# A change to a kernel

A Trainium2 kernel in raw Bass. Each change is traced through the code before it is run; then its result is given, and at the end why.

## The inputs

From the reference program:

~~~python
D_MODEL = 1024
BATCH = 1
SEQ = 1024
DEPTH = 1
DEC_BATCH = 1
DEC_SEQ = 1024
PAST_LEN = 128
HEAD_DIM = 64
HEADS_PER_GROUP = 4
ATTN_PATTERNS = ((128, 1), (512, 4), (2048, 16))
N_ATTN_HEADS = HEADS_PER_GROUP * len(ATTN_PATTERNS)
ATTN_WIDTH = N_ATTN_HEADS * HEAD_DIM
ATTN_OUT_WIDTH = HEADS_PER_GROUP * HEAD_DIM
ROPE_DIM = HEAD_DIM // 4
ROPE_THETA = 500000.0
POOL_WINDOWS = (2, 4, 8, 16)
POOL_WIDTH = D_MODEL // 2
POOL_GROUP = POOL_WIDTH // len(POOL_WINDOWS)
IN_WIDTH = POOL_WIDTH + 3 * ATTN_WIDTH
D_FF = -(-8 * D_MODEL // (3 * 256)) * 256
BLOCK_Q = 64
NORM_EPS = 1e-6
kernel_name = "gated_pool_dilated_attn_encoder"
_drawn_inputs = setup_inputs
def setup_inputs(seed: int = 0) -> dict:
    key = jax.random.key(seed)
    ks = jax.random.split(key, 18)
    f32 = jnp.float32
    def dense(k, shape, fan_in):
        return jax.random.normal(k, shape, f32) * (fan_in ** -0.5)
    def gain(k, shape):
        return 1.0 + 0.05 * jax.random.normal(k, shape, f32)
    return {
        "x_prompt": jax.random.normal(ks[0], (BATCH, SEQ, D_MODEL), f32),
        "x_sample": jax.random.normal(ks[1], (DEC_BATCH, DEC_SEQ, D_MODEL), f32),
        "norm_mix": gain(ks[2], (DEPTH, D_MODEL)),
        "w_in": dense(ks[3], (DEPTH, D_MODEL, IN_WIDTH), D_MODEL),
        "pool_maps": dense(ks[4], (DEPTH, len(POOL_WINDOWS), POOL_GROUP, POOL_GROUP), POOL_GROUP),
        "pool_scale": gain(ks[5], (DEPTH, POOL_WIDTH)),
        "w_up_pool": dense(ks[6], (DEPTH, POOL_WIDTH, D_MODEL), POOL_WIDTH),
        "w_up_attn": dense(ks[7], (DEPTH, ATTN_OUT_WIDTH, D_MODEL), ATTN_OUT_WIDTH),
        "w_gate": dense(ks[8], (DEPTH, D_MODEL, 2 * D_MODEL), D_MODEL),
        "b_gate": 0.02 * jax.random.normal(ks[9], (DEPTH, 2 * D_MODEL), f32),
        "w_out": dense(ks[10], (DEPTH, D_MODEL, D_MODEL), D_MODEL),
        "norm_ffn": gain(ks[11], (DEPTH, D_MODEL)),
        "w_ffn_gate": dense(ks[12], (DEPTH, D_MODEL, D_FF), D_MODEL),
        "w_ffn_up": dense(ks[13], (DEPTH, D_MODEL, D_FF), D_MODEL),
        "w_ffn_down": dense(ks[14], (DEPTH, D_FF, D_MODEL), D_FF),
        "norm_final": gain(ks[15], (D_MODEL,)),
    }
def setup_inputs(seed=0):
    import zlib
    import numpy as np
    out = dict(_drawn_inputs(seed))
    spreads = {}
    factors = {'b_gate': 8.0}
    for name, (base, spread) in spreads.items():
        noise = np.random.default_rng([zlib.crc32(name.encode()), seed]).standard_normal(out[name].shape)
        drawn = base * np.exp(spread * noise) if base else spread * noise
        out[name] = __import__('jax').numpy.asarray(drawn.astype(out[name].dtype))
    for name, factor in factors.items():
        out[name] = (out[name] * factor).astype(out[name].dtype)
    return out
~~~

## The kernel

This version passes the check below. Parts that the changes do not touch are left out, as marked.

~~~python
from contextlib import ExitStack
import numpy as np
import concourse.bass as bass
from concourse import mybir
F32 = mybir.dt.float32
F32R = mybir.dt.float32r
ALU = mybir.AluOpType
ACT = mybir.ActivationFunctionType
AX_X = mybir.AxisListType.X
P = 128
SEQS, T, D = 2, 1024, 1024
KD = D // P
TT = T // P
H2 = 512
HEAD, HPG, GROUPS = 64, 4, 3
# ... lines 16 to 42 left out
DOWN = (("A11", 0, True, ((0, 0),)), ("S1", 1, True, ((1, 1),)), ("S2", 0, False, ((0, 1),)),
        ("S4", 1, False, ((0, 1),)), ("S3", 0, False, ((1, 0), (1, 1))), ("A12", 1, True, ((0, 0),)),
        ("A22", 0, True, ((1, 0),)))
OUT_ADDS = 2 * TT
ADDED_BY = [OUT_ADDS + 4 * sum(len(p[3]) for p in DOWN[:o]) for o in range(len(DOWN) + 1)]
# ... lines 48 to 51 left out
FINAL = ((4, 6, 0, 2, 5, 7, 1, 3), (0, 2, 4, 6, 1, 3, 5, 7))
# ... lines 53 to 115 left out
IN_FRONT = 9
FIRST_PARTS = ([(part, p) for p in range(4) for part in ("A11", "A12")]
               + [("S2", 0), ("A22", 0), ("S2", 1), ("S2", 3), ("S2", 2)] + [("S1", p) for p in range(4)]
               + [("S3", p) for p in (0, 1, 3, 2)] + [("A22", p) for p in (1, 2, 3)] + [("S4", p) for p in range(4)])
FIRST_BANKS = (0, 1, 6, 2, 3, 4, 5, 7, 1, 2, 3, 4, 5, 7, 2, 3, 4, 7, 5, 4, 2, 7, 5, 4, 7, 5, 4, 7)
PARTS_AT = (FIRST_PARTS, [(part, p) for p in range(4) for part in TR_ORDER])
PART_AT = [{key: f for f, key in enumerate(parts)} for parts in PARTS_AT]
TILES_AT = [{key: n for n, key in enumerate(keys)} for keys in ([(p, e) for e in range(2) for p in range(4)],
                                                              [(p, e) for p in range(4) for e in range(2)])]
def place(s, m):
    return m if s or m >= len(OPENING) else PLACE[m]
def placed(s, k):
    return k if s or k >= len(OPENING) else OPENING[k]
def mix_count(s, part, p):
    c = ("S1", "S2", "S3", "S4").index(part)
    if s:
        return 4 * p + c + 1
    return (2 * p + 1, 2 * p + 2, 7 + p, 10 + p)[c]
def tr_bank(s, n):
    return TR_BANK[n] if s else FIRST_BANKS[n]
EARLY = {1: (0,)}
# ... lines 137 to 142 stand in the diff
LEAD = 3
def slot_of(s, m):
    if m < FRONT:
        return (2, 3, 1, 0)[place(s, m) % RING]
    return RING if m == FRONT else (1, 0, 2, 3)[(m - FRONT - 1) % RING]
PER_SEQ = {
    "ssx_ready": 8, "stdx_ready": 8, "ss_ready": 16, "std_ready": 16, "xn_ready": 16, "mix_made": 11, "tr_full": 28, "shi_ready": 28, "s_ready": 28,
    "fill_full": 16, "a21_ready": 5, "sum_made": 20, "hi2_ready": 31, "pure_ready": 21, "low_ready": 10,
    "t_made": PAIR_SUMS + 4 * KC, "thi_ready": N_OPS, "t_ready": N_OPS, "prod_done": N_OPS,
    "p1_copied": N_PAIRS, "sums_done": 5 * N_PAIRS,
    "rope_read": 24, "qk_ready": 24, "c11_copied": N_VP + N_SPILL, "vt_full": 12, "vst_ready": 12,
    "s_full": N_DUOS, "masked": 2 * N_DUOS, "far_zero": 4, "negmax_ready": N_DUOS, "p_ready": N_DUOS, "pt_full": N_DUOS,
    "pt_ready": N_DUOS, "o_full": N_QUADS, "o_ready": N_QUADS,
    "pooled_ready": 8, "mix_hi_ready": 4,
    "mixed_ready": 4, "diff_ready": 1, "weight_ready": 1, "coef_ready": 1, "coef_hi": 1, "coef_split": 1, "sel_ready": 1, "cT_zero": 1, "cT_full": 1, "cT_ready": 1,
    "ct_full": 12, "ct_read": 12, "two_merged": 4, "merged": 2,
    "mhi_ready": 2, "mT_ready": 2,
    "wu_hi_ready": 2 * TT, "wu_ready": 2 * TT, "up_full": 4 * TT, "sig_ready": 2 * TT, "a_read": 2 * TT, "b_read": 2 * TT,
    "y_sum": TT, "yhi_ready": TT, "y_ready": TT, "wo_hi_ready": N_WO, "wo_ready": N_WO, "wo_used": 21,
    "out_full": OUT_ADDS, "x_added": OUT_ADDS + 32,
    "silu_done": 2 * FF_PAIRS, "ff_done": 2 * FF_PAIRS, "ff_mixed": 2 * FF_PAIRS,
    "dhi_ready": 7 * KC, "d_ready": 7 * KC, "down_full": 21, "fin_ready": TT,
# ... lines 165 to 170 left out
DMA_SEMS.update({f"tiles_stored{q}": 2 for q in range(4)})
# ... lines 172 to 182 left out
def due(name, s, n):
    step = 16 if name in DMA_SEMS else 1
    return (s * PER_SEQ[name] + n) * step
# ... lines 186 to 209 left out
class Chain:
    def __init__(self, eng, sem):
        self.eng, self.sem, self.n = eng, sem, 0
    def link(self, ins):
        self.n += 1
        ins.then_inc(self.sem, 1)
        self.eng.wait_ge(self.sem, self.n)
def encoder(nc, x, w_in, maps, w_up_pool, w_up_attn, w_gate, w_out, w_fg, w_fu, w_fd,
# ... lines 218 to 220 left out
    with ctx:
        def sem(name):
            return ctx.enter_context(nc.semaphore(name))
# ... lines 224 to 228 left out
        XR = 4 * SP_
        WR = XR + 32768
# ... lines 231 to 233 left out
        X = at("X", XR, [TT, D])
# ... lines 235 to 237 left out
        xb = [[[at(f"xb{s}_{p}_{e}", o, [D]) for e, o in enumerate(os)] for p, os in enumerate(xb_at[s])] for s in range(SEQS)]
# ... lines 239 to 242 left out
        mixed1 = [[[at(f"mixed1_{s}_{p}_{c}", o, [4, P]) for c, o in enumerate(os)] for p, os in enumerate(mixed_at[s])]
                  for s in range(SEQS)]
        gain1 = [at(f"gain1_{s}", (EX + 8192, S3_ + 24576)[s], [D]) for s in range(SEQS)]
        squares1 = [at(f"squares1_{s}", (XR + 4096, S3_ + 20480)[s], [D]) for s in range(SEQS)]
# ... lines 247 to 269 left out
        upp = [at(f"upp{r}", WX + 4096 * r, [D]) for r in range(2)]
        folded = at("folded", WX + 8192, [D])
# ... lines 272 to 285 left out
        Y = at("Y", 0, [4, 7, D], F32R)
        wo_raw = [at(f"wo_raw{r}", o, [D]) for r, o in enumerate((WX, WX + 4096, EX + 4096))]
        wo_at = (WX + 8192, WR + 24576, WR + 8192)
        wo_hi = [at(f"wo_hi{r}", o, [D], F32R) for r, o in enumerate(wo_at)]
        wo_lo = [at(f"wo_lo{r}", o + 4096, [D], F32R) for r, o in enumerate(wo_at)]
        xn2 = [at(f"xn2_{p}", WR + 16384 * (1 - p % 2), [2, D]) for p in range(4)]
# ... lines 292 to 296 left out
        gain2, squares2 = at("gain2", SR, [D]), at("squares2", S3_, [D])
        squares2_last = at("squares2_last", WR + 4096, [D])
        act_f = [at(f"act_f{r}", WR + 8192 * r, [2, 2, H2]) for r in range(2)]
        comb = [at(f"comb{c}", WR + 32768 + 2048 * c, [H2]) for c in range(2)]
        r_at = [[S2_, S2_ + 2048, WX + 16384, WX + 18432, SR, SR + 2048, SR + 4096] + [WR + 2048 * n for n in range(4)],
                [4096 + 2048 * k for k in range(KC)], [4096 + 22528 + 2048 * k for k in range(KC)]]
        R = [[at(f"R{r}_{k}", o, [H2]) for k, o in enumerate(r_at[r])] for r in range(3)]
        d_raw = [at(f"d_raw{r}", WX + 2048 * r, [H2]) for r in range(4)]
        d_at = (WR + 8192, WR + 12288, WX + 8192, WX + 12288)
        d_hi = [at(f"d_hi{r}", o, [H2], F32R) for r, o in enumerate(d_at)]
        d_lo = [at(f"d_lo{r}", o + 2048, [H2], F32R) for r, o in enumerate(d_at)]
        g_fin, squares3 = at("g_fin", WR + 32768, [D]), at("squares3", S3_ + 16384, [D])
        g_odd, squares4 = at("g_odd", WR, [D]), at("squares4", WR + 4096, [D])
        off = [SR + 6144]
        def small(name, shape):
            n = int(np.prod(shape)) * 4
            o = off[0]
            off[0] = o + (n + 31) // 32 * 32
            return at(name, o, shape)
        ident_sb = small("ident_sb", [P])
        p_scale, b_g, edge_sb = small("p_scale", [4]), small("b_g", [16]), small("edge_sb", [4, 16])
# ... lines 318 to 326 stand in the diff
        upp_in = [sem(f"upp_in{r}") for r in range(2)]
        sems = {name: sem(name) for name in PER_SEQ}
        (ssx_ready, stdx_ready, ss_ready, std_ready, xn_ready, mix_made, tr_full, shi_ready, s_ready,
         fill_full, a21_ready, sum_made, hi2_ready, pure_ready, low_ready, t_made, thi_ready, t_ready, prod_done,
         p1_copied, sums_done, rope_read, qk_ready, vt_full, vst_ready, s_full, masked, far_zero,
         negmax_ready, p_ready, pt_full, pt_ready, o_full, o_ready, pooled_ready,
         mix_hi_ready, mixed_ready, diff_ready, weight_ready, coef_ready, coef_hi, coef_split, sel_ready, cT_zero, cT_full,
         cT_ready, ct_full, ct_read, two_merged, merged, mhi_ready,
         mT_ready, wu_hi_ready, wu_ready, up_full, sig_ready, a_read, b_read, y_sum, yhi_ready, y_ready, wo_hi_ready,
         wo_ready, wo_used, out_full, x_added, silu_done, ff_done, ff_mixed, dhi_ready, d_ready, down_full, fin_ready,
         wraw_half, tab_in, godd_in, mask_in, gmix_in, gffn_in, gfin_in, uh_in, mix_stored, xr_in, st_in) = (
            sems[name] for name in PER_SEQ if not name[-1].isdigit() and name != "c11_copied")
        c11_copied = sems["c11_copied"]
        (wraw_in, qk_stored, qa_in, va_in, gst_stored, ot_in, o_stored, st_stored, wu_in, gl_in, ff_stored, a12_stored) = (
            [sems[f"{name}{r}"] for r in range(2)] for name in (
                "wraw_in", "qk_stored", "qa_in", "va_in", "gst_stored", "ot_in", "o_stored", "st_stored", "wu_in", "gl_in",
                "ff_stored", "a12_stored"))
        wo_in = [sems[f"wo_in{r}"] for r in range(3)]
        xl_in, xh_in, tiles_stored, ml_in, r_in, d_in = (
            [sems[f"{name}{r}"] for r in range(4)]
            for name in ("xl_in", "xh_in", "tiles_stored", "ml_in", "r_in", "d_in"))
# ... lines 348 to 362 left out
        def parts_of(xs):
            return [a[:, c * H2:(c + 1) * H2].rearrange("p (k c) -> p k c", c=P) for a in xs for c in range(2)]
        def natural(a, g):
            return a.rearrange("p (i r) -> p r i", r=DIL[g])
        def by_residue(p, h):
            return oT[p].rearrange("p (r i) -> p r i", r=DIL[p // 2])[:, :, half(h, DIL[p // 2])]
        def half(h, parts=1):
            return slice(h * H2 // parts, (h + 1) * H2 // parts)
        def quarter_at(p, part, j):
            if p:
                i = QUARTERS.index(part)
                return ps[:, 4 + i, :].rearrange("p (k c) -> p k c", c=P), slice(0, 4), FILLS.index((p, i)) + 1
            c = 256 * (part[2] == "2")
            b = 7 if part[1] == "2" else 6
            return (ps[:, b, c:c + 256].rearrange("p (k c) -> p k c", c=P), slice(2 * j, 2 * j + 2),
                    2 * j + (1 if b == 7 else 2))
        x_t = x.rearrange("s (t p) d -> s t p d", p=P)
        out_t = out.rearrange("s (t p) d -> s t p d", p=P)
        block = ctx.enter_context(nc.Block())
        @block.sync
        def _(sp):
# ... lines 384 to 389 left out
            def pair_columns(n):
# ... lines 391 to 398 left out
                if n < FF0:
                    j = n - SPILL0 - 2
                    return (w_gate_c, P * j), (w_gate_c, D + P * j)
# ... lines 402 to 409 left out
            def store_out(s, n):
                sp.wait_ge(fin_ready, due("fin_ready", s, n + 1))
                sp.dma_start(out_t[s, FINAL[s][n]], X[:, FINAL[s][n], :]).then_inc(tiles_stored[n // 2], 16)
# ... lines 413 to 429 left out
            def last_tokens(s):
                if s:
# ... lines 432 to 437 left out
                    sp.wait_ge(tiles_stored[0], due("tiles_stored0", s, 0))
# ... lines 439 to 452 left out
            def store_v(s, g, c):
                h, j = RESULTS[c]
                sp.wait_ge(vst_ready, due("vst_ready", s, 4 * g + c + 1))
                sp.dma_start(v_rows[g, half(h), P * j:P * j + P].rearrange("(b p) c -> p b c", p=P), vst[c][:, :, :]
                             ).then_inc(v_stored[g], 16)
            def store_spill(s, n, c):
# ... lines 459 to 463 left out
                sp.dma_start(sp_rows[2 * (n - SPILL0) + j][:, half(h)], gst[c % 2][:, :]).then_inc(gst_stored[c % 2], 16)
# ... lines 465 to 472 left out
            def load_v(s, p):
                g, c = p // 2, slice(P * (p % 2), P * (p % 2 + 1))
# ... lines 475 to 501 left out
            def load_channels(s, e):
# ... lines 503 to 510 left out
                dst, src = (Uh[:, 8:8 + H2 + 8], slice(0, H2 + 8)) if h == 0 else (Uh[:, 0:8 + H2], slice(H2 - 8, T))
                sp.dma_start(dst, sp_rows[g][:, src]).then_inc(uh_in, 16)
            def store_mix(s, e):
                g, h = POOL_JOBS[e]
                sp.wait_ge(pooled_ready, due("pooled_ready", s, e + 1))
                sp.dma_start(mix_rows[g][:, half(h)], Uh[:, 8:8 + H2]).then_inc(mix_stored, 16)
# ... lines 517 to 538 left out
            def load_up(s, j):
# ... lines 540 to 543 left out
                c = slice(P * j, P * j + P)
# ... lines 545 to 558 left out
            def store_part(i, part, src, stored):
                sp.dma_start(d_rows[PARTS.index(part), i], src).then_inc(stored, 16)
# ... lines 561 to 575 left out
            def load_rows(s, m):
# ... lines 577 to 592 left out
                sp.dma_start(R[r][k][:, :], w_fd_r[c * KC + k][:, half(j)]).then_inc(r_in[q % 4], 16)
            def load_part(s, m):
# ... lines 595 to 598 left out
                sp.dma_start(d_raw[r][:, :], d_rows[PARTS.index(DOWN[o][0]), k]).then_inc(d_in[r], 16)
            for s in range(SEQS):
# ... lines 601 to 606 left out
                for m in range(FRONT):
# ... lines 608 to 613 left out
                    if o == 0 and (1 if s else 2) <= n < FF0 - 1:
                        sp.wait_ge(t_ready, due("t_ready", s, place(s, 7 * n - 1) + 1))
                        if s and n == 1:
                            sp.wait_ge(fin_ready, due("fin_ready", s, 0))
# ... lines 618 to 624 left out
                    if n >= SPILL0 and o in (3, 5, 6):
                        store_spill(s, n, (3, 5, 6).index(o))
# ... lines 627 to 686 left out
                for op in range(4, N_WO):
                    if op < 8:
                        for t in (2 * op - 8, 2 * op - 7):
                            sp.dma_start(X[:, t, :], x_t[s, t]).then_inc(xr_in, 16)
                    load_out(s, op)
                for h in range(2):
                    sp.wait_ge(wo_ready, due("wo_ready", s, N_WO - 2 + h))
                    for j, (w, c) in enumerate(pair_columns(FF0)):
                        rows = slice(4 * h, 4 * h + 4)
                        sp.dma_start(wraw_of(s, FF0)[:, rows, j, :], w[:, rows, c:c + P]
                                     ).then_inc(wraw_in[FF0 % 2] if h else wraw_half, 16)
                sp.wait_ge(x_added, due("x_added", s, OUT_ADDS))
# ... lines 699 to 701 left out
                    for n in (FF0 + 2 * i + 2, FF0 + 2 * i + 3):
                        sp.wait_ge(t_ready, due("t_ready", s, 7 * (n - 1)))
                        load_pair(s, n)
                    store_diagonal(s, i)
                    store_a12(s, i)
                    store_sums(s, i)
                sp.wait_ge(ff_stored[0], due("ff_stored0", s, 30))
                sp.wait_ge(ff_stored[1], due("ff_stored1", s, 30))
                for m in range(N_PROD, N_OPS):
                    load_rows(s, m)
                    load_part(s, m)
                    if m == N_PROD + 3:
                        store_diagonal(s, steps - 1)
                    if m == N_PROD + 4:
                        store_a12(s, steps - 1)
                    if m == N_PROD + 5:
                        store_sums(s, steps - 1, range(2))
                    if m == N_PROD + 6:
                        store_sums(s, steps - 1, range(2, 4))
                    if m == N_PROD + 3 * KC and s + 1 < SEQS:
# ... lines 722 to 729 stand in the diff
                return parts_of([xb[s][p][0], xb[s][p][1]]), [a[:, :, :] for a in mixed1[s][p]]
            def mix_s1(s, p):
                (_, _, a21, a22), (s1, _, _, _) = quarters_and_sums(s, p)
                pool.wait_ge(xn_ready, due("xn_ready", s, TILES_AT[s][p, 1] + 1))
                if s and p == 2:
                    pool.wait_ge(tr_full, due("tr_full", s, 7))
                nc.gpsimd.tensor_tensor(s1, a21, a22, ALU.add).then_inc(mix_made, 1)
            def mix_s2(s, p):
                (a11, _, _, _), (s1, s2, _, _) = quarters_and_sums(s, p)
                pool.wait_ge(mix_made, due("mix_made", s, mix_count(s, "S1", p)))
                nc.gpsimd.tensor_tensor(s2, s1, a11, ALU.subtract).then_inc(mix_made, 1)
            def mix_s3(s, p):
                (a11, _, a21, _), (_, _, s3, _) = quarters_and_sums(s, p)
                nc.gpsimd.tensor_tensor(s3, a11, a21, ALU.subtract).then_inc(mix_made, 1)
            def mix_s4(s, p):
                (_, a12, _, _), (_, s2, _, s4) = quarters_and_sums(s, p)
                pool.wait_ge(mix_made, due("mix_made", s, mix_count(s, "S2", p)))
                nc.gpsimd.tensor_tensor(s4, a12, s2, ALU.subtract).then_inc(mix_made, 1)
            def sum_low(s, p, parts=SUM_PARTS):
                for part in parts:
                    n = PARTS.index(part)
                    pool.wait_ge(hi2_ready, due("hi2_ready", s, HI2[part, p][-1]))
                    nc.gpsimd.tensor_tensor(S[:, p, n, 1, :, :], mixed2[p][MADE.index(part)][:, :, :],
# ... lines 753 to 774 left out
            def merge_sum(s, q, h):
                i = 2 * q + h
                pool.wait_ge(ct_read, due("ct_read", s, 3 * i + 2))
                total = natural(mT[q][:, half(h)], 1)
# ... lines 779 to 855 left out
            def up_low(s, j):
# ... lines 857 to 859 left out
                for a, rows in enumerate((slice(0, 4), slice(4, 6))):
# ... lines 861 to 870 left out
            for s in range(SEQS):
# ... lines 872 to 925 left out
                for m in range(N_PROD, N_OPS):
                    o, k = divmod(m - N_PROD, KC)
                    low_part(s, m, rows_of(o, k))
                    for i in range(len(SUMS_AT) if s + 1 < SEQS else 0):
# ... lines 930 to 937 left out
        def _(pe):
# ... lines 939 to 948 left out
            def part_transposes(s, fs):
                made = {"S1": 1, "S2": 2, "S3": 3, "S4": 4}
                for f in fs:
# ... lines 952 to 955 left out
                    src = {"A11": low[:, 0:H2], "A12": low[:, H2:D], "A22": high[:, H2:D]}
# ... lines 957 to 998 left out
            def scores(s, duo):
                first = PAIR_BANKS[duo % 2]
                for unit in (2 * duo, 2 * duo + 1):
# ... lines 1002 to 1008 left out
                    for h in range(2):
                        if unit % 2 == 0:
                            bank_read(first + h)
                        rows = slice(HEAD * h, HEAD * h + HEAD)
# ... lines 1013 to 1032 left out
            def prob_v(s, q):
# ... lines 1034 to 1038 left out
                for duo in (2 * q, 2 * q + 1):
                    pT, c0 = probT[duo % 2], 2 * P * (duo % 2)
                    for us in ((slice(0, 2),) if g == 1 else (slice(0, 1), slice(1, 2))):
                        tiles = window(g, (2 * duo + us.start) % TT)[2]
                        for c, v in enumerate(tiles):
                            length = v_tokens(g)[v][1]
                            for h in range(2):
                                rows = slice(HEAD * h, HEAD * h + HEAD)
# ... lines 1047 to 1071 left out
            def fold_maps(g):
# ... lines 1073 to 1078 left out
                for h in range(2):
                    ins = nc.tensor.matmul(ps[:, 6 + h, :], mapsT[:, g, :], upp[g % 2][:, half(h)], start=True, stop=True)
# ... lines 1081 to 1090 left out
            def spread_coefficients(s, f):
# ... lines 1092 to 1097 left out
                nc.tensor.matmul(ps[:, b, :], sel[:, 2 * g + q, :, :].rearrange("r h e -> r (h e)"), coefT[:, half(h)],
# ... lines 1099 to 1194 left out
            def up_products(s, j, a):
# ... lines 1196 to 1198 left out
                for h in range(2):
# ... lines 1200 to 1203 left out
                    for k, hl in enumerate(rows):
# ... lines 1205 to 1207 left out
                        ins = three(ps[:, b, :], w, [x[:, half(h)] for x in hl], k == 0, k == len(rows) - 1)
                    ins.then_inc(up_full, 1)
                    last[b] = (("a_read", "b_read")[a], s, 2 * j + h + 1)
            def out_products(s, visit, tiles):
# ... lines 1212 to 1217 left out
                for t in tiles:
                    for n in range(2):
                        b = 2 * OUT_ROUNDS[rnd][0].index(t) + n
# ... lines 1221 to 1223 left out
                        ins = three(ps[:, b, :], w, [a[r][:, half(n)] for a in (wo_hi, wo_lo)], v == 0, v == 7)
                        if v == 7:
                            ins.then_inc(out_full, 1)
                            last[b] = ("x_added", s, 2 * t + n + 1)
                if v < 7 and t == OUT_ROUNDS[rnd][0][-1]:
                    ins.then_inc(wo_used, 1)
            def down_products(s, m, ts=range(4)):
# ... lines 1231 to 1235 left out
                for t in ts:
# ... lines 1237 to 1245 left out
                    if k == KC - 1:
                        last[b] = ("x_added", s, ADDED_BY[o + 1] - 4 + t + 1)
            for s in range(SEQS):
# ... lines 1249 to 1282 left out
                for m in range(N_PROD, N_OPS if s + 1 < SEQS else N_OPS - TAIL):
                    down_products(s, m)
                    o, k = divmod(m - N_PROD, KC)
                    if o == 6 and s + 1 < SEQS:
                        part_transposes(s + 1, EARLY.get(k, ()))
                if s + 1 == SEQS:
# ... lines 1289 to 1292 left out
        def _(act):
# ... lines 1294 to 1297 left out
            nc.scalar.activation(root[:, :], eps[:, :], ACT.Sqrt)
            def blocks(a):
                return a.rearrange("p (k c) -> p k c", c=P)
            def stats(s, n, t, x_now, squares):
                nc.scalar.activation(squares[:, :], x_now, ACT.Square, accum_out=ss[:, t:t + 1]).then_inc(ss_ready, 1)
                act.wait_ge(ss_ready, due("ss_ready", s, n))
                nc.scalar.activation(std[:, t:t + 1], ss[:, t:t + 1], ACT.Sqrt,
                                     bias=eps[:, :], scale=1.0 / D).then_inc(std_ready, 1)
            def first_stats(s, p, es=range(2)):
                for e in es:
                    act.wait_ge((xl_in, xh_in)[e][p], due(f"x{'lh'[e]}_in{p}", s, 1))
                    t, n = slice(2 * p + e, 2 * p + e + 1), TILES_AT[s][p, e] + 1
                    nc.scalar.activation(squares1[s][:, :], xb[s][p][e][:, :], ACT.Square, accum_out=ssx[:, t]
                                         ).then_inc(ssx_ready, 1)
                    act.wait_ge(ssx_ready, due("ssx_ready", s, n))
                    nc.scalar.activation(stdx[:, t], ssx[:, t], ACT.Sqrt, bias=eps[:, :], scale=1.0 / D
                                         ).then_inc(stdx_ready, 1)
            def second_stats(s, t):
                act.wait_ge(x_added, due("x_added", s, 2 * t + 2))
                if t == 7:
                    act.wait_ge(fill_full, due("fill_full", s, 8))
                stats(s, t + 1, t, X[:, t, :], squares2 if t < 7 else squares2_last)
            def part_his(s, fs):
                for f in fs:
# ... lines 1322 to 1326 left out
                    nc.scalar.copy(S[:, p, PARTS.index(part), 0, :, :], blocks(ps[:, tr_bank(s, f), :])
                                   ).then_inc(shi_ready, 1)
            def quarter_his(s, p, j=0, parts=PURE):
                for part in parts:
                    quarter, ks, n = quarter_at(p, part, j)
                    act.wait_ge(fill_full, due("fill_full", s, n))
                    nc.scalar.copy(S[:, p, PARTS.index(part), 0, ks, :], quarter).then_inc(hi2_ready, 1)
# ... lines 1334 to 1339 left out
            def sum_his(s, p, parts=SUM_PARTS):
                for part in parts:
# ... lines 1342 to 1344 left out
                    nc.scalar.copy(S[:, p, PARTS.index(part), 0, :, :], mixed2[p][MADE.index(part)][:, :, :]
# ... lines 1346 to 1403 left out
            def exp_duo(s, duo):
                act.wait_ge(negmax_ready, due("negmax_ready", s, duo + 1))
                for unit in (2 * duo, 2 * duo + 1):
                    wid, c = window(unit // UNITS, unit % TT)[1], 256 * (unit % 2)
                    for h in range(2):
                        k0 = at_key(unit // UNITS, unit % TT)
                        ins = nc.scalar.activation(prob[duo % 2][:, unit % 2, h, k0:k0 + wid],
                                                   ps[:, PAIR_BANKS[duo % 2] + h, c:c + wid], ACT.Exp,
                                                   bias=st[:, unit // TT % 2, unit % TT, h:h + 1],
                                                   scale=HEAD ** -0.5,
                                                   accum_out=st[:, unit // TT % 2, unit % TT, 2 + h:3 + h])
                ins.then_inc(p_ready, 1)
            def evict_probs(s, duo):
# ... lines 1417 to 1420 left out
                banks, pT = slice(PAIR_BANKS[duo % 2], PAIR_BANKS[duo % 2] + 2), probT[duo % 2]
# ... lines 1422 to 1439 left out
            def scale_maps():
                act.wait_ge(maps_turned, 1)
                for g in range(POOL_GROUPS):
                    ins = nc.scalar.activation(mapsT[:, g, :], ps[:, 6, g * P:(g + 1) * P], ACT.Identity,
                                               scale=p_scale[:, g:g + 1])
# ... lines 1445 to 1471 left out
            def up_hi(s, j):
# ... lines 1473 to 1476 left out
                for rows in (slice(0, 4), slice(4, 6)):
                    nc.scalar.copy(wu_hi[r][:, rows, :], wu_raw[r][:, rows, :]).then_inc(wu_hi_ready, 1)
            def sigmoid(s, j, a):
                r = j % 2
                act.wait_ge(gl_in[r], due(f"gl_in{r}", s, j // 2 + 1))
                nc.scalar.activation(gl[r][:, a, :], gl[r][:, a, :], ACT.Sigmoid,
                                     bias=b_g[:, 8 * a + j:8 * a + j + 1]).then_inc(sig_ready, 1)
# ... lines 1484 to 1505 left out
            def ff_pair(s, n):
                if n > FF0:
                    first_product(s, n)
                for o in range(7):
                    operand_hi(s, 7 * n + o + 4)
                    if n == N_PAIRS - 1 and o > 2:
                        part_hi(s, N_PROD + o - 3)
                    if (n - FF0) % 2 == 0 and o in (2, 4, 5, 6):
                        silu(s, n, (2, 4, 5, 6).index(o))
            def part_hi(s, m):
                d = m - N_PROD
                act.wait_ge(d_in[d % 4], due(f"d_in{d % 4}", s, d // 4 + 1))
                if d in (2, 3):
                    act.wait_ge(t_ready, due("t_ready", s, N_PROD))
                elif d > 3:
                    act.wait_ge(prod_done, due("prod_done", s, m - 3))
                nc.scalar.copy(d_hi[d % 4][:, :], d_raw[d % 4][:, :]).then_inc(dhi_ready, 1)
            def final_stats(s, n):
                t = FINAL[s][n]
                act.wait_ge(x_added, due("x_added", s, ADDED_BY[6] if n < 4 else ADDED_BY[6] + t // 2 + 1))
# ... lines 1526 to 1531 stand in the diff
            for s in range(SEQS):
                if s == 0:
                    for p in range(4):
                        first_stats(s, p, (0,))
                    part_his(s, range(5))
                    operand_hi(s, 0)
                    part_his(s, range(5, 7))
                    operand_hi(s, 2)
                    first_stats(s, 0, (1,))
                    part_his(s, range(7, 8))
                    first_stats(s, 1, (1,))
                    first_product(s, 0)
                    first_stats(s, 2, (1,))
                    operand_hi(s, 7)
                    first_stats(s, 3, (1,))
                    operand_hi(s, 9)
                    operand_hi(s, 1)
                    first_product(s, 1)
                    part_his(s, range(8, 11))
                    operand_hi(s, 4)
# ... lines 1552 to 1557 left out
                else:
                    operand_hi(s, 2)
                    operand_hi(s, 3)
                    final_stats(s - 1, 4)
                    first_product(s, 0)
                    final_stats(s - 1, 5)
                    store_out(s - 1, 4)
                    store_out(s - 1, 5)
                for m in range(FRONT):
# ... lines 1567 to 1589 left out
                    if s and m in (3, 4):
                        final_stats(s - 1, 3 + m)
# ... lines 1592 to 1665 left out
                quarter_his(s, 3, 0, ("A11",))
                copy_a21(s, 3)
                quarter_his(s, 3, 0, ("A22", "A12"))
                first_product(s, FF0)
                sum_his(s, 3, ("S2", "S3", "S1"))
                sum_his(s, 2, ("S4",))
                sum_his(s, 3, ("S4",))
                for n in range(FF0, N_PAIRS):
                    ff_pair(s, n)
                for m in range(N_PROD, N_OPS):
                    o, k = divmod(m - N_PROD, KC)
                    if o == 6 and s + 1 < SEQS:
                        part_his(s + 1, EARLY.get(k - 1, ()))
                    if m + 4 < N_OPS:
                        part_hi(s, m + 4)
                        operand_hi(s, m + 4)
                    if o == 2 and k == 0:
                        act.wait_ge(ff_stored[0], due("ff_stored0", s, 36))
                        act.dma_start(g_fin[:, :], norm_final.partition_broadcast(P)).then_inc(gfin_in, 16)
                    if s + 1 < SEQS and (o, k) in STATS_AT:
# ... lines 1686 to 1700 stand in the diff
            chain = Chain(dve, dve_chain)
            V_ = nc.vector
            def blocks(a):
                return a.rearrange("p (k c) -> p k c", c=P)
            def normed(s, n, t, out, src, gain, ready):
                dve.wait_ge(std_ready, due("std_ready", s, n))
                chain.link(V_.reciprocal(rstd[:, t:t + 1], std[:, t:t + 1]))
                V_.scalar_tensor_tensor(out=out, in0=src, scalar=rstd[:, t:t + 1], in1=gain[:, :],
                                        op0=ALU.mult, op1=ALU.mult).then_inc(ready, 1)
            def first_norm(s, t):
                if t == 0:
                    dve.wait_ge(gmix_in, due("gmix_in", s, 1))
                x = xb[s][t // 2][t % 2][:, :]
                dve.wait_ge(stdx_ready, due("stdx_ready", s, TILES_AT[s][t // 2, t % 2] + 1))
                chain.link(V_.reciprocal(rstdx[:, t:t + 1], stdx[:, t:t + 1]))
                V_.scalar_tensor_tensor(out=x, in0=x, scalar=rstdx[:, t:t + 1], in1=gain1[s][:, :],
                                        op0=ALU.mult, op1=ALU.mult).then_inc(xn_ready, 1)
            def last_pair():
                return parts_of(xb[0][3]), [a[:, :, :] for a in mixed1[0][3]]
            def last_pair_first():
# ... lines 1721 to 1737 left out
            def second_norm(s, t):
# ... lines 1739 to 1742 left out
                normed(s, t + 1, t, xn2[t // 2][:, t % 2, :], X[:, t, :], gain2, xn_ready)
            def part_los(s, fs):
                for f in fs:
                    part, p = PARTS_AT[s][f]
                    part = PARTS.index(part)
# ... lines 1748 to 1750 left out
            def quarter_low(s, p, part, j=0):
                quarter, ks, _ = quarter_at(p, part, j)
                n = PARTS.index(part)
# ... lines 1754 to 1778 left out
            def sum_lows(s, p, parts):
                for part in parts:
                    n = PARTS.index(part)
                    dve.wait_ge(hi2_ready, due("hi2_ready", s, HI2[part, p][-1]))
                    V_.tensor_tensor(S[:, p, n, 1, :, :], mixed2[p][MADE.index(part)][:, :, :],
# ... lines 1784 to 1821 left out
            def rope_job(s, n, c):
# ... lines 1823 to 1834 left out
                V_.tensor_tensor(r_c, ps[:, bank_of(s, n, c), :], rope_cos[:, half(h)], ALU.mult)
                V_.stream_shuffle(r_sh, ps[:, bank_of(s, n, c), :], partner).then_inc(rope_read, 1)
                dve.wait_ge(rope_read, due("rope_read", s, job + 1))
                chain.link(V_.tensor_tensor(r_s[:, :], r_sh, rope_sin[:, half(h)], ALU.mult))
                if s and n < 2 and c == 0:
                    dve.wait_ge(tiles_stored[2 + n], due(f"tiles_stored{2 + n}", s, 0))
# ... lines 1841 to 1847 left out
            def softmax_duo(s, duo):
# ... lines 1849 to 1867 left out
                V_.tensor_scalar(st[:, p % 2, qb:qb + 2, 0:2].rearrange("p u h -> p h u"), mx[:, :, :],
                                 -HEAD ** -0.5, None, ALU.mult).then_inc(negmax_ready, 1)
# ... lines 1870 to 1873 left out
            def window_sums(s, e, ks):
                g, h = POOL_JOBS[e]
                if ks[0] == 0:
                    dve.wait_ge(uh_in, due("uh_in", s, e + 1))
                    pad = slice(0, 8) if h == 0 else slice(H2 + 8, H2 + 16)
# ... lines 1879 to 1884 left out
            def window_means(s, e):
# ... lines 1886 to 1889 left out
                chain.link(V_.tensor_tensor(at_edge, at_edge, edge_sb[:, g, 8 * h:8 * h + 8], ALU.mult))
                V_.scalar_tensor_tensor(out=Uh[:, 8:8 + H2], in0=cur[:, a:a + H2], scalar=1.0 / w, in1=Uh[:, 8:8 + H2],
                                        op0=ALU.mult, op1=ALU.subtract).then_inc(pooled_ready, 1)
# ... lines 1893 to 1902 left out
            def merge_coefficients(s):
# ... lines 1904 to 1906 left out
                chain.link(V_.tensor_tensor(heads(den), heads(d3[:, 0, :]), dens[0], ALU.mult))
                for g in (1, 2):
                    chain.link(V_.tensor_tensor(heads(part), heads(d3[:, g, :]), dens[g], ALU.mult))
                    chain.link(V_.tensor_tensor(den, den, part, ALU.add))
                chain.link(V_.reciprocal(den, den))
                V_.tensor_tensor(d3[:, :, :], d3[:, :, :], den.unsqueeze(1).broadcast_to([P, 3, 32]), ALU.mult
# ... lines 1913 to 1923 left out
            def merge_step(s, f):
# ... lines 1925 to 1931 left out
                V_.tensor_tensor(natural(mT[q][:, half(h)], g) if g == 0 else o, o, natural(spread, g), ALU.mult
# ... lines 1933 to 1937 left out
                total = natural(mT[q][:, half(h)], g)
# ... lines 1939 to 1949 left out
            def gated(s, j):
                g = gl[j % 2]
                for a, read in enumerate((a_read, b_read)):
                    dve.wait_ge(sig_ready, due("sig_ready", s, 2 * j + a + 1))
                    for h in range(2):
                        dve.wait_ge(up_full, due("up_full", s, UP_COUNT[j, a, h]))
                        V_.tensor_tensor(g[:, a, half(h)], g[:, a, half(h)], ps[:, 4 * (j % 2) + 2 * a + h, :], ALU.mult
# ... lines 1957 to 1961 left out
                c = slice(j * P, (j + 1) * P)
                V_.tensor_tensor(Y[:, :, 4:7:2, c], g[:, 0, :].rearrange("p (a e c) -> p a e c", e=2, c=P),
                                 Y[:, :, 3:7:2, c].bitcast(F32), ALU.subtract).then_inc(y_ready, 1)
            def add_projected(s, *tiles):
                for t in tiles:
                    for n in range(2):
                        dve.wait_ge(out_full, due("out_full", s, 2 * t + n + 1))
                        xs = X[:, t, half(n)]
                        V_.tensor_tensor(xs, xs, ps[:, 2 * (t % 3) + n, :], ALU.add).then_inc(x_added, 1)
# ... lines 1971 to 1976 left out
            def times(s, n, c):
# ... lines 1978 to 1985 left out
                V_.tensor_tensor(a, a, ps[:, bank0(n) + c, :], ALU.mult).then_inc(ff_done, 1)
# ... lines 1987 to 2006 left out
                    a, b, c = r2, r3, r2
                else:
                    dve.wait_ge(thi_ready, due("thi_ready", s, N_PROD + 5 * KC + k + 1))
                    dve.wait_ge(t_ready, due("t_ready", s, N_PROD + 2 * KC + k + 1))
                    a, b, c = r1, r3, r1
                V_.tensor_tensor(a, b, c, ALU.subtract).then_inc(t_made, 1)
            def add_quarter(s, o, which, ts=range(4)):
                _, group, _, quarters = DOWN[o]
                h, n = quarters[which]
                for t in ts:
                    if t == 3:
                        dve.wait_ge(prod_done, due("prod_done", s, N_PROD + KC * (o + 1)))
                    else:
                        dve.wait_ge(down_full, due("down_full", s, 3 * o + t + 1))
                    if o == 3:
                        dve.wait_ge(x_added, due("x_added", s, ADDED_BY[2] + t + 1))
                    xs = X[:, 2 * t + h, half(n)]
                    V_.tensor_tensor(xs, xs, ps[:, 4 * group + t, :], ALU.add).then_inc(x_added, 1)
            def final_norm(s, n):
                t = FINAL[s][n]
# ... lines 2027 to 2032 stand in the diff
                        first_norm(s, 2 * p)
                    part_los(s, range(6))
                    first_norm(s, 1)
                    part_los(s, range(6, 8))
                    for p in range(1, 4):
                        first_norm(s, 2 * p + 1)
                    last_pair_first()
                    part_los(s, range(8, 11))
                    last_pair_third()
                    part_los(s, range(11, 14))
                    last_pair_fourth()
                    part_los(s, range(14, 17))
                    after_product(s, 1)
                    third_pair_fourth()
                    part_los(s, range(17, 24))
                    after_product(s, 3)
                    after_product(s, 4)
                    part_los(s, range(24, 27))
                    rope_job(s, 0, 0)
                    part_los(s, range(27, 28))
                dve.wait_ge(const_in, 16 * 3)
                for m in range(FRONT + 1):
# ... lines 2055 to 2062 left out
                    if m and n < N_QK and o in (2, 4, 5, 6) and not (s == 0 and done in (2, 9)):
                        rope_job(s, n, (2, 4, 5, 6).index(o))
                    if s and m in (5, 6):
                        final_norm(s - 1, 1 + m)
# ... lines 2067 to 2136 left out
                for n in range(FF0, N_PAIRS):
                    for o in range(7):
                        after_product(s, 7 * n + o)
                        if n == N_PAIRS - 1 and o > 2:
                            part_low(s, N_PROD + o - 3)
                        if (n - FF0) % 2 and o in (2, 4, 5, 6):
                            times(s, n, (2, 4, 5, 6).index(o))
                for m in range(N_PROD, N_OPS):
                    o, k = divmod(m - N_PROD, KC)
                    if k == 0 and o:
                        add_quarter(s, o - 1, 0)
                    if k == 1 and o == 5:
                        add_quarter(s, o - 1, 1)
                    if o == 6 and s + 1 < SEQS:
                        part_los(s + 1, EARLY.get(k - 1, ()))
                    if m + 4 < N_OPS:
                        part_low(s, m + 4)
                    o_soon, k_soon = divmod(m + 5 - N_PROD, KC)
                    if o_soon in (1, 2, 4):
                        rows_sum(s, o_soon, k_soon)
                    if o == 5:
                        rows_sum(s, 5, k)
                    if o == 6 and k == 2:
                        dve.wait_ge(gfin_in, due("gfin_in", s, 1))
                    if s + 1 < SEQS and (o, k) in NORMS_AT:
# ... lines 2162 to 2167 stand in the diff
                    final_norm(s, 4)
                    final_norm(s, 5)
# ... lines 2170 to 2176 stand in the diff
    inv = (THETA ** (-np.arange(ROPE_HALF, dtype=np.float32) / ROPE_HALF)).astype(np.float32)
    ang = np.arange(T, dtype=np.float32)[:, None] * inv[None, :]
    cos, sin = np.cos(ang.astype(np.float64)).T, np.sin(ang.astype(np.float64)).T
    rope = np.zeros((P, 2, T), np.float32)
    rope[:, 0] = 1.0
    for h in range(2):
        a, b = HEAD * h, HEAD * h + ROPE_HALF
        rope[a:b, 0], rope[b:b + ROPE_HALF, 0] = cos, cos
        rope[a:b, 1], rope[b:b + ROPE_HALF, 1] = -sin, sin
    q, k = np.arange(P)[:, None], np.arange(256)[None, :]
    masks = np.stack([np.where(np.abs(k - o - q) <= RADIUS, 0.0, -BIG) for o in (64, 0)], 1)
    kk = np.arange(P)[None, :]
    diag = np.where(q % 2 == kk % 2, 0.0, -BIG)
    edge = np.ones((P, POOL_GROUPS, 16), np.float32)
    for g in range(POOL_GROUPS):
        w = 2 << g
        for c in range(16):
            i = c if c < 8 else T - 16 + c
            edge[:, g, c] = w / (min(i + w // 2, T) - max(i - w // 2, 0))
    return rope, masks.astype(np.float32), diag.astype(np.float32), np.eye(P, dtype=np.float32), edge
WEIGHTS = ("w_in", "pool_maps", "w_up_pool", "w_up_attn", "w_gate", "w_out", "w_ffn_gate", "w_ffn_up",
           "w_ffn_down", "norm_mix", "norm_ffn", "norm_final", "pool_scale", "b_gate")
COLUMNS = ("pool_scale", "b_gate")
def kernel(**inputs):
# ... lines 2201 to 2218 left out
    up_rows = nc.dram_tensor("up_rows", (P, POOL_GROUPS, D), F32, kind="Internal").ap()
    d_rows = nc.dram_tensor("d_rows", (7, KC, P, H2), F32, kind="Internal").ap()
    out = nc.dram_tensor("out", (SEQS, T, D), F32, kind="ExternalOutput").ap()
# ... lines 2222 to 2225 left out
~~~

## The check

Each version is built for the chip and then run in the instruction-level simulator with its race detector on. The run must end, and the outputs must be finite and agree with the reference within bounds. A version can fail by a data race, a semaphore race, a deadlock, NaN or inf, wrong values, a read of memory that it has not written, or a refusal by the build. The simulator fills memory that was never written with NaN and refuses most reads of bytes that still belong to an earlier tile.

## Change 1, to the kernel above

~~~diff
--- before.py
+++ after.py
@@ -137,6 +137,7 @@
 EARLY.update({k: tuple(range(3 * k - 5, 3 * k - 2)) for k in range(2, KC)})
 STATS_AT = ((2, 10), (3, 2), (3, 6), (3, 9))
 FINAL_AT = ((5, 6, 7, 8), (2, 3, 6, 7))
+REST_AT = (4, 5, 8, 9)
 NORMS_AT = ((3, 0), (3, 1), (3, 4), (3, 6), (4, 4), (4, 8), (6, 3), (6, 4))
 SUMS_AT = ((4, 1), (4, 4), (4, 7), (4, 10), (6, 4), (6, 5), (6, 6), (6, 7), (6, 8), (6, 8), (6, 9), (6, 10))
 TAIL = 3
@@ -318,9 +319,11 @@
         eps, root = small("eps", [1]), small("root", [1])
         ss, std, rstd, mx = small("ss", [TT]), small("std", [TT]), small("rstd", [TT]), small("mx", [2, 2])
         ssx, stdx, rstdx = small("ssx", [TT]), small("stdx", [TT]), small("rstdx", [TT])
+        rest_ss, rest = small("rest_ss", [4]), small("rest", [4])
         mn, wden, d3 = small("mn", [32]), small("wden", [32]), small("d3", [3, 32])
         assert off[0] <= EX and base + EX + 14336 <= nc.sbuf_usable_end
         ps = ctx.enter_context(nc.psum_tensor("ps", [P, 8, H2], F32))
+        rest_by_act, rest_by_dve, rest_stored = (sem(n) for n in ("rest_by_act", "rest_by_dve", "rest_stored"))
         eps_set, const_in, dve_chain, maps_in, maps_turned, mapsT_ready, folded_full, folded_ready, folded_stored, last_made, ident_in = (
             sem(n) for n in ("eps_set", "const_in", "dve_chain", "maps_in", "maps_turned", "mapsT_ready", "folded_full",
                              "folded_ready", "folded_stored", "last_made", "ident_in"))
@@ -722,8 +725,15 @@
                         sp.wait_ge(prod_done, due("prod_done", s, N_PROD))
                         first_tokens(s + 1)
                 if s + 1 == SEQS:
-                    for n in range(TT):
+                    for n in range(4):
                         store_out(s, n)
+                    for n in range(4, TT):
+                        t = FINAL[s][n]
+                        sp.wait_ge(fin_ready, due("fin_ready", s, n + 1))
+                        sp.dma_start(out_t[s, t][:, half(0)], X[:, t, half(0)]).then_inc(tiles_stored[n // 2], 16)
+                        if n < TT - 1:
+                            sp.wait_ge(rest_by_act, 8 + n - 3)
+                            sp.dma_start(out_t[s, t][:, half(1)], X[:, t, half(1)]).then_inc(rest_stored, 16)
         @block.gpsimd
         def _(pool):
             def quarters_and_sums(s, p):
@@ -1526,6 +1536,28 @@
                 if n == 4 and s + 1 < SEQS:
                     act.wait_ge(t_ready, due("t_ready", s + 1, 0))
                 stats(s, TT + n + 1, t, X[:, t, :], squares3 if n < 4 else squares4)
+            def rest_stats(n):
+                t, i = FINAL[SEQS - 1][n], slice(n - 4, n - 3)
+                act.wait_ge(x_added, due("x_added", SEQS - 1, ADDED_BY[5]))
+                nc.scalar.activation(squares4[:, half(1)], X[:, t, half(1)], ACT.Square, accum_out=rest_ss[:, i]
+                                     ).then_inc(rest_by_act, 1)
+                act.wait_ge(rest_by_act, 2 * (n - 4) + 1)
+                nc.scalar.activation(rest[:, i], rest_ss[:, i], ACT.Identity, bias=eps[:, :], scale=1.0 / D
+                                     ).then_inc(rest_by_act, 1)
+            def closing_stats(n):
+                s, t, i = SEQS - 1, FINAL[SEQS - 1][n], slice(n - 4, n - 3)
+                act.wait_ge(x_added, due("x_added", s, ADDED_BY[6] + t // 2 + 1))
+                nc.scalar.activation(squares4[:, half(0)], X[:, t, half(0)], ACT.Square, accum_out=ss[:, t:t + 1]
+                                     ).then_inc(ss_ready, 1)
+                act.wait_ge(ss_ready, due("ss_ready", s, TT + n + 1))
+                act.wait_ge(rest_by_act, 2 * (n - 3))
+                nc.scalar.activation(std[:, t:t + 1], ss[:, t:t + 1], ACT.Sqrt, bias=rest[:, i], scale=1.0 / D
+                                     ).then_inc(std_ready, 1)
+            def norm_rest(n):
+                t = FINAL[SEQS - 1][n]
+                act.wait_ge(rest_by_dve, 4 + n - 3)
+                xs = X[:, t, half(1)]
+                nc.scalar.activation(xs, xs, ACT.Copy, scale=rstd[:, t:t + 1]).then_inc(rest_by_act, 1)
             def store_out(s, n):
                 act.wait_ge(fin_ready, due("fin_ready", s, n + 1))
                 act.dma_start(out_t[s, FINAL[s][n]], X[:, FINAL[s][n], :]).then_inc(tiles_stored[n // 2], 16)
@@ -1686,15 +1718,22 @@
                         first_stats(s + 1, STATS_AT.index((o, k)))
                     if o == 6 and k in FINAL_AT[s]:
                         final_stats(s, FINAL_AT[s].index(k))
+                    if s + 1 == SEQS and o == 6 and k in REST_AT:
+                        rest_stats(4 + REST_AT.index(k))
                     if o == 6 and k > 8 and s + 1 < SEQS:
                         operand_hi(s + 1, k - 9)
                 if s + 1 < SEQS:
                     part_his(s + 1, EARLY[KC - 1])
                 else:
                     for n in range(4, TT):
-                        final_stats(s, n)
+                        closing_stats(n)
+                        norm_rest(n)
+                    t = FINAL[s][TT - 1]
+                    act.wait_ge(rest_by_act, 12)
+                    act.dma_start(out_t[s, t][:, half(1)], X[:, t, half(1)]).then_inc(rest_stored, 16)
             for q in range(4):
                 act.wait_ge(tiles_stored[q], due(f"tiles_stored{q}", SEQS, 0))
+            act.wait_ge(rest_stored, 16 * 4)
         @block.vector
         def _(dve):
             nc.vector.memset(eps[:, :], EPS).then_inc(eps_set, 1)
@@ -2027,6 +2066,18 @@
                 if n == 4 and s + 1 < SEQS:
                     dve.wait_ge(godd_in, due("godd_in", s, 1))
                 normed(s, TT + n + 1, t, X[:, t, :], X[:, t, :], g_fin if n < 4 or s + 1 == SEQS else g_odd, fin_ready)
+            def scale_rest(n):
+                xs = X[:, FINAL[SEQS - 1][n], half(1)]
+                dve.wait_ge(rest_by_act, 2 * (n - 4) + 1)
+                V_.tensor_tensor(xs, xs, g_fin[:, half(1)], ALU.mult).then_inc(rest_by_dve, 1)
+            def closing_norm(n):
+                s, t = SEQS - 1, FINAL[SEQS - 1][n]
+                xs = X[:, t, half(0)]
+                dve.wait_ge(std_ready, due("std_ready", s, TT + n + 1))
+                V_.reciprocal(rstd[:, t:t + 1], std[:, t:t + 1]).then_inc(rest_by_dve, 1)
+                dve.wait_ge(rest_by_dve, 4 + n - 3)
+                V_.scalar_tensor_tensor(out=xs, in0=xs, scalar=rstd[:, t:t + 1], in1=g_fin[:, half(0)],
+                                        op0=ALU.mult, op1=ALU.mult).then_inc(fin_ready, 1)
             for s in range(SEQS):
                 if s == 0:
                     for p in range(4):
@@ -2162,6 +2213,8 @@
                         first_norm(s + 1, NORMS_AT.index((o, k)))
                     if o == 6 and k - 2 + s in FINAL_AT[s]:
                         final_norm(s, FINAL_AT[s].index(k - 2 + s))
+                    if s + 1 == SEQS and o == 6 and k - 1 in REST_AT:
+                        scale_rest(4 + REST_AT.index(k - 1))
                 if s + 1 < SEQS:
                     add_quarter(s, 6, 0)
                     part_los(s + 1, EARLY[KC - 1])
@@ -2170,7 +2223,7 @@
                 else:
                     add_quarter(s, 6, 0, (0, 1))
                     for t in range(4):
-                        final_norm(s, 4 + t)
+                        closing_norm(4 + t)
                         if t < 2:
                             add_quarter(s, 6, 0, (t + 2,))
 def constants():
~~~

### Trace

1. The diff, in order.
   - `REST_AT = (4, 5, 8, 9)` is a new schedule for `o == 6`.
   - Small buffers `rest_ss` and `rest`, each [P, 4] floats, and semaphores `rest_by_act`, `rest_by_dve`, `rest_stored` are added.
   - SP splits the stores of n = 4..7 into halves.
   - ScalarE gains `rest_stats`, `closing_stats` and `norm_rest`. These touch `squares4`, `X`, `rest_ss`, `rest`, `ss`, `std`.
   - The ScalarE loop calls `rest_stats` at k = 4, 5, 8, 9. Its tail is rewritten, with one more DMA and a final wait.
   - VectorE gains `scale_rest` and `closing_norm`, called at k = 5, 6, 9, 10 and in the tail.

2. Is the right half of the odd tiles complete when it is squared? `FINAL[1]` gives t = 1, 3, 5, 7 for n = 4..7. Quarter (1,1) occurs in `DOWN` at S1 (o = 1) and S3 (o = 4). `OUT_ADDS` is 16, so `ADDED_BY[5]` = 16 + 4*(1+1+1+1+2) = 40. VectorE issues `add_quarter(s, 4, 1)` at o = 5, k = 1, which brings `x_added` to 40. Only A22, on quarter (1,0), comes later for odd tiles. The wait at 40 is therefore exact for `half(1)`, and the left half waits at 44 + t//2 + 1 = 45..48.

3. `rest_by_act` counts: each `rest_stats` adds 2, so squares are done at 1, 3, 5, 7 and the four calls end at 8. `scale_rest(n)` waits 2*(n-4)+1 = 1, 3, 5, 7, after the Square that reads the same bytes. `norm_rest` makes 9, 10, 11, 12. SP waits 9, 10, 11 for n = 4, 5, 6, and ScalarE waits 12 for n = 7. One in-order engine makes all the increments, so no other increment can meet a wait.

4. `rest_by_dve` counts: four `scale_rest` calls give 4. `closing_norm(4..7)` reciprocals give 5, 6, 7, 8, and both VectorE and `norm_rest` wait 5..8. The reciprocal is therefore complete before either engine reads `rstd`. The in-place writes of `half(1)` are scaled on VectorE and then on ScalarE, in that order. No hang appears: of VectorE's counts `closing_stats(n)` itself waits only for `x_added` and `norm_rest(n)` only for the reciprocal of `closing_norm(n)`, and VectorE adds t = 0, 1 before the first `closing_norm` and t = 2, 3 after the first two.

5. Arithmetic: `rest` = sum of the right half / D + eps. Then `std` = sqrt(sum of the left half / D + rest). That is the same statistic. `rest_stored` receives three DMAs from SP and one from ScalarE, 64 = 16 * 4, with only a full-total wait. `tiles_stored[2]` and `[3]` still receive two DMAs each. The small tiles add 64 bytes.

6. Where does the new scratch lie? `squares4` is `at("squares4", WR + 4096, [D])`, bytes WR+4096 to WR+8192. `squares4[:, half(1)]` is WR+6144 to WR+8192. Formerly `squares4` was written only for n >= 4, after a wait for adds of o = 6, so the last products had finished. Now its right half is written at o = 6, k = 4. Who else owns these bytes then?

7. `r_at[0]` ends with `[WR + 2048 * n for n in range(4)]`, after seven entries. With KC = 11, `R[0][7..10]` sit at WR, WR+2048, WR+4096 and WR+6144. `R[0][10]` is exactly WR+6144 to WR+8192, the same 2048 bytes as `squares4[:, half(1)]`.

8. Is `R[0]` live in o = 6? `rows_sum` for o = 5 uses `a, b, c = r1, r3, r1`, so row r1 is overwritten with r3 - r1, the operand for the A22 products. The binding of r1 and the body of `rows_of` are left out. The printed lines still separate the candidates. In sequence 0, o = 6 also runs `part_his(s + 1, EARLY...)` and `part_los`, which with the calls after the loop fill all 28 parts of `S`, three at a time after the first. `Y` at 0 has 4*7*1024*4 = 114688 bytes, and `S` with its hi and low copies has the same size. `R[1]` at 4096 and `R[2]` at 26624 would lie in the portion written for p = 0 and 1 at k = 3 to 6, if `S` starts at 0 as the layout suggests. Rows for k = 6..10 could not survive there. Only `R[0]`, scattered outside that region, can hold the o = 6 rows, which also matches the name r1 as the first of three.

9. Run the ScalarE loop for s = 1, o = 6. At k = 4 it issues `operand_hi(m + 4)`, row 8, then `rest_stats(4)`, which writes `R[0][10]`. At k = 5 comes row 9, then `rest_stats(5)`, another write. At k = 6, `operand_hi` reads row 10, which now holds squares of X. Row 10 was made by VectorE in `rows_sum(s, 5, 10)`, before `x_added` reached 44, and nothing rewrites it afterwards.

10. Is the Pool reader ordered? GpSimd runs `low_part(s, m, rows_of(o, k))` for every m, so it reads row 10 for m = N_OPS - 1. On ScalarE, k = 7 and k = 8 satisfy `m + 4 < N_OPS` no more, so no operand wait precedes `rest_stats(6)` at k = 8. That call waits only for `x_added` 40, long past, and the `final_stats` waits stand at 44. Nothing makes ScalarE await the Pool read of row 10. The Trainium skill's overview page says the engines run in parallel and are ordered only by semaphores. The writes at k = 8 and 9 are thus unordered with that read.

11. Would the earlier overwrites alone matter? They put squares into the last contraction block of A22, so the values would be wrong too. The race at the same bytes is recorded during the run, before any comparison of outputs.

12. Forecast: the counts, halves and stores hold together. The fault is early reuse of `squares4[:, half(1)]` over `R[0][10]`, with an unordered ScalarE write against the Pool read. The identity of r1 rests on inference, since its line is left out. A data race is expected first, with wrong values behind it.

Verdict before the run: it fails with a data race (chance of passing: 12 in 100).

### Result

The version read memory that it had not written, or went out of bounds.

~~~text
RuntimeError: Attempt to read data for sbuf tensor R0_10_249 (id: 206) accessed memory that's potentially conflicting with
  - squares4_287 (line 227, 
~~~

## Trying a fix

Steps 7 to 9 found it: R0_10_249 (id 206) is `R[0][10]`, and squares4_287 (line 227, where the message is cut) is `squares4`, whose right half shares its bytes. `rest_stats` needs other scratch: `squares3` is already written by ScalarE at k = 2, 3, 6, 7.

~~~diff
--- before.py
+++ after.py
@@ -1540,5 +1540,5 @@
                 t, i = FINAL[SEQS - 1][n], slice(n - 4, n - 3)
                 act.wait_ge(x_added, due("x_added", SEQS - 1, ADDED_BY[5]))
-                nc.scalar.activation(squares4[:, half(1)], X[:, t, half(1)], ACT.Square, accum_out=rest_ss[:, i]
+                nc.scalar.activation(squares3[:, half(1)], X[:, t, half(1)], ACT.Square, accum_out=rest_ss[:, i]
                                      ).then_inc(rest_by_act, 1)
                 act.wait_ge(rest_by_act, 2 * (n - 4) + 1)
~~~

`rest_stats` no longer writes `R[0][10]`. ScalarE has waited for `x_added` 44 before its first write to `squares3`, and `ss_ready` or `rest_by_act` separates successive squares there. `closing_stats` still writes `squares4[:, half(0)]`, over `R[0][9]`, but only after adds of o = 6. No count or space total changes. The main risk is a fault in the tail, such as `ACT.Copy` with a per-partition scale, that the stopped run never reached. Chance of passing: 88 in 100.

The patched version passed the check.

The run confirms that moving the square to `squares3` ends the refusal, and that the `ACT.Copy` scaling and the rest of the tail pass; the patched version was not run on a chip. The patch cures the fault, adds no order and gives up no part of the change. The printed code shows no other place to mend: for the statistics of sequence 1, `squares4[:, half(0)]` is still written only behind the `x_added` waits of `closing_stats`.

## Why change 1 failed

The deciding rule comes from the code: scratch may be written over a row's bytes only after that row's last read. `x_added` at 40 covers the adds into X and says nothing of row 10. In the passing kernel, the statistics of sequence 1 first wrote `squares4` after `ADDED_BY[6] + t // 2 + 1`, hence after an add that needs the A22 product of row 10. The values would be wrong on a chip too: squares would enter A22's last block (not run).

The trace in hindsight. Steps 6 to 9 reached the cause; step 12 ranked it wrongly. Step 9 had ScalarE write over row 10 at k = 4 and 5 and read the row at k = 6. These are in program order on one engine, so any schedule that gets that far meets a read of bytes that hold another tile's data, which the simulator refuses. The message names the tile but not the reader, and the body of `operand_hi` is left out, so the reader at k = 6 is inferred.

Step 11 said "The race at the same bytes is recorded during the run, before any comparison of outputs" and treated the overwrites as wrong values only. It assumed that such a read executes. The check's own text, a refused read of bytes that still belong to an earlier tile, pointed to the refusal. The writes that the Pool race of step 10 needs stand at k = 8 and 9, behind the read at k = 6 that ends the run if it is the refused one. In o = 6 of sequence 1 the patched version does not write those bytes, so it has no such race.

Step 8's timing is too broad: ScalarE issues `operand_hi(m + 4)`, so it reads row k + 4 at step k, in part before `part_his` or `part_los` writes those bytes. Its conclusion holds, since the message names `R[0][10]`.

Step 6's "the last products had finished" is too broad: the first add waits only for the last product of t = 0. That still implies that row 10 was converted.

To carry over. When work on a scratch tile is moved earlier, compute the bytes of the slice it writes and compare them with each tile still to be read in the new phase. The simulator refuses most reads of bytes that another tile has overwritten, even ordered ones, so rank such a read above a race that stands later in the program.
